# A change to a kernel

A Trainium2 kernel in raw Bass. Each change is traced through the code before it is run; then its result is given, and at the end why.

## The inputs

From the reference program:

~~~python
D_MODEL = 1024
BATCH = 1
SEQ = 256
DEPTH = 2
N_MIXERS = 2
GRID_W = 64
Q_BLOCK = 128
EPS = 1e-6
A_HEAD_DIM = 64
A_N_HEADS = D_MODEL // (2 * A_HEAD_DIM)
A_ROT = A_HEAD_DIM // 4
ROPE_THETA_1D = 500000.0
B_HEAD_DIM = 128
B_N_HEADS = D_MODEL // B_HEAD_DIM
B_N_KV = max(1, B_N_HEADS // 4)
B_GROUP = B_N_HEADS // B_N_KV
ROPE_THETA_AXIAL = 10000.0
D_FF = -(-8 * D_MODEL // (3 * 256)) * 256
N_A_LAYERS = (DEPTH + 1) // 2
N_B_LAYERS = DEPTH // 2
DEPTH_2 = 1
GMLP_WIDTH = 768
GMLP_GROUPS = 4
GMLP_GROUP_DIM = GMLP_WIDTH // GMLP_GROUPS
GMLP_CHUNK = 128
HEAD_DIM = 64
HEADS_PER_GROUP = 4
DILATED_GROUPS = ((128, 1), (512, 4), (2048, 16))
N_ATTN_GROUPS = 3
N_ATTN_HEADS = N_ATTN_GROUPS * HEADS_PER_GROUP
ATTN_WIDTH = N_ATTN_HEADS * HEAD_DIM
ATTN_OUT_WIDTH = HEADS_PER_GROUP * HEAD_DIM
ATTN_BLOCK = 128
ROPE_THETA = 500000.0
ROT_DIM = HEAD_DIM // 4
N_BRANCHES = 2
IN_WIDTH = 2 * GMLP_WIDTH + 3 * ATTN_WIDTH + N_BRANCHES * D_MODEL
D_FF_2 = 2816
def setup_inputs(seed=0):
    out = dict(first_inputs(seed))
    for name, value in second_inputs(seed + 1).items():
        if name != "x":
            out[name + "_2"] = value
    return out
def setup_inputs(seed=0):
    import zlib
    import numpy as np
    out = dict(_drawn_inputs(seed))
    spreads = {}
    factors = {'ada_b': 2.785,
     'norm1_g': 8.0,
     'norm2_g': 5.829,
     'a_lam_q1': 3.585,
     'a_lam_k1': 8.0,
     'a_lam_q2': 8.0,
     'a_subln_g': 8.0,
     'b_qnorm_g': 8.0,
     'b_knorm_g': 8.0,
     'mix_norm_g_2': 4.736,
     'gmlp_norm_g_2': 8.0,
     'ffn_norm_g_2': 10.926,
     'conv_b_2': 31.464,
     'final_norm_g_2': 8.064}
    for name, (base, spread) in spreads.items():
        noise = np.random.default_rng([zlib.crc32(name.encode()), seed]).standard_normal(out[name].shape)
        drawn = base * np.exp(spread * noise) if base else spread * noise
        out[name] = __import__('jax').numpy.asarray(drawn.astype(out[name].dtype))
    for name, factor in factors.items():
        out[name] = (out[name] * factor).astype(out[name].dtype)
    return out
~~~

## The kernel

This version passes the check below. Parts that the changes do not touch are left out, as marked.

~~~python
import math
from contextlib import ExitStack
import numpy as np
import concourse.bass as bass
from concourse import mybir
F32 = mybir.dt.float32
F32R = mybir.dt.float32r
I32 = mybir.dt.int32
ALU = mybir.AluOpType
ACT = mybir.ActivationFunctionType
AX = mybir.AxisListType
P = 128
D = 1024
S = 256
T = S // P
KD = D // P
FF = 2816
KF = FF // P
CH = 512
HC = CH // 2
NCH_FF = FF // HC
EPS = 1e-6
SIDE = 8
VECS = 11
W2_COLS = 5888
LAM_INIT = 0.8 - 0.6 * math.exp(-0.3 * 0)
TWO_PI = 2 * math.pi
ROUND = 1.5 * 2.0 ** 23
QKV_A, WO_A, IN_0, OUT_0, QKV_B, WO_B, IN_1, OUT_1 = 0, 24, 32, 76, 98, 110, 118, 162
IN_C, TAIL_C, BR_A, BR_B, OUT_C, UP_C, DOWN_C, END = 184, 228, 230, 236, 238, 246, 290, 312
RAW = 4
SPL = 6
LOOP = 8
TILES_A = [(c, u) for u0 in (0, 2) for c in range(3) for u in (u0, u0 + 1)] + [(c, u) for c in range(3, 6) for u in range(4)]
BANKS_A = (0, 1, 2, 1, 0, 1)
CHUNK_DONE_A = {7: 0, 9: 1, 11: 2, 15: 3, 19: 4, 23: 5}
BANKS_FREE_A = {12: 2, 20: 4}
ADA_SLOTS = 4
EARLY = 10
VECTORS = 12
def fold_table():
    after = dict(zip(range(16, 36), (6, 8, 9, 11, 12, 14, 15, 16, 18, 19, 20, 22, 23, 24, 26, 27, 28, 28, 29, 29)))
    after.update({36: 30, 37: 30, 38: 31, 39: 31})
    for a0, q0 in ((40, 39), (48, 52), (56, 65), (64, 78)):
        after.update({a0 + n: q0 + n * 4 // 3 for n in range(8)})
    after.update(dict(zip(range(72, 80), (88, 89, 91, 92, 93, 94, 96, 97))))
    after.update(dict(zip(range(80, 88), (98, 99, 104, 105, 114, 115, 116, 117))))
    after.update({88 + n: 130 + 3 * n for n in range(8)})
    return after
FOLD_AFTER = fold_table()
LOAD_BEFORE = {**FOLD_AFTER, 33: 29, 34: 30, 35: 31, 36: 32, 37: 32, 38: 33, 39: 33}
REDUCE_AFTER = {59: 6, 72: 7, 93: 9}
TAKE_AFTER = {68: 6, 81: 7, 99: 9}
GATES = (2, 5, 8, 11)
COLUMN = {g: n for n, g in enumerate(g for g in range(VECTORS) if g not in GATES)}
SHARED_WITH = {4: 0, 6: 4, 7: 6, 9: 7, 10: 3}
QK_STEPS_A = {13: 0, 14: 1, 15: 2, 16: 3, 18: 4, 19: 5, 20: 6, 21: 7}
LEAD, LEAD_EV = 3, 2
SCORE_BANKS_A = (0, 4, 0, 2, 0, 2, 0, 2)
PAIR_BANKS_A = (5, 5, 4, 5)
PV_BANKS_A = (5, 6, 7, 5, 6, 7, 6, 7)
CHUNKS_B = (2, 0, 1)
K_STEP_B, K_SCALE_STEP_B = 3, 5
SKEW = 4
def pieces(o):
    return ((0, 4), (4, 8)) if o == 4 else ((0, 2), (2, 4), (4, 6), (6, 8))
def pieces_done(o, t, p):
    first = sum(2 * len(pieces(n)) for n in range(o))
    return first + (p * T + t + 1 if o == 4 else t * len(pieces(o)) + p + 1)
OLD = {0: 0, 1: 1, 4: 2}
TURNED = {0: 0, 1: 1}
HALF = D // 2
SPATIAL_STEP, QK_STEPS = 26, (28, 29, 30)
Y_STEP, ATT_STEP = 31, 48
SCORE_STEPS, PROBT_STEPS, PV_STEPS = (33, 40), (36, 38, 43, 45), (37, 39, 44, 46)
MASK_STEPS, EXP_STEPS = (33, 34, 40, 41), (34, 36, 41, 43)
def c_bank(c):
    return c % 2 if c < 8 else 0
def first_steps(steps, n):
    return {step: index for step, index in steps.items() if index < n}
def at(const, turn=None, per=0):
    return const if turn is None else const + turn * per
def cols(start, turn, per, size):
    first = start if turn is None else start + turn * per
    return slice(first, first + size)
def program(nc, x_in, c_in, ada_w, ada_b, norm1_g, norm2_g, a_w_qkv, a_w_o, lq1, lk1, lq2, lk2,
            subln_g, b_w_qkv, b_w_o, qnorm_g, knorm_g, f_w_in, f_w_out, final_g, positions,
            mix_g, w_in_c, gmlp_g, w_spatial, b_spatial, w_branch_a, w_branch_b, w_out_c, ffn_g_c,
            w_up_c, conv_w, conv_b, w_down_c, final_g_c, rope_a, rope_b, inv_freq, masks, out):
    ctx = ExitStack()
    with ctx:
        def sem(name):
            return ctx.enter_context(nc.semaphore(name))
        def sb(name, shape, dt=F32):
            return ctx.enter_context(nc.sbuf_tensor(name, shape, dt))
        raw = sb("raw", [P, RAW, 2, CH])
        ada = sb("ada", [P, ADA_SLOTS, 2, CH])
        w_hi = sb("w_hi", [P, SPL, 2, CH], F32R)
        w_lo = sb("w_lo", [P, SPL, 2, CH], F32R)
        h_hi = sb("h_hi", [P, KD, S], F32R)
        h_lo = sb("h_lo", [P, KD, S], F32R)
        x = sb("x", [P, T, D])
        ident = sb("ident", [P, P])
        ones = sb("ones", [P, P])
        vecs = sb("vecs", [P, 237])
        cond = sb("cond", [P, KD])
        half = sb("half", [P, 20])
        mod = sb("mod", [P, 8 * VECTORS])
        gains = sb("gains", [P, KD])
        stat = sb("stat", [P, 188])
        ada_acc = sb("ada_acc", [P, 2, CH])
        gate_row = sb("gate_row", [P, D])
        rope_a_sb = sb("rope_a_sb", [P, T, 2, 16])
        rope_c_sb = sb("rope_c_sb", [P, T, 2, 16])
        w_spT = sb("w_spT", [P, 4, P])
        REG_U = 2 * KF * S * 4
        REG_P = T * W2_COLS * 4
        u_base = nc.sbuf_base
        u_base = (u_base + 63) // 64 * 64
        p_base = u_base + REG_U
        arena = sb("arena", [P, (REG_U + REG_P) // 4 + 16])
        def at_u(name, shape, first, dt=F32):
            return nc.alloc_sbuf_tensor_at(name, shape, dt, offset=u_base + 4 * first)
        def at_p(name, shape, first, dt=F32):
            return nc.alloc_sbuf_tensor_at(name, shape, dt, offset=p_base + 4 * first)
        u_hi = at_u("u_hi", [P, KF, S], 0, F32R)
# ... lines 127 to 152 left out
        hf = at_p("hf", [P, KD, S], 2048)
# ... lines 154 to 171 left out
        c_rows = at_p("c_rows", [KD, P], 11504)
# ... lines 173 to 177 left out
        bank = [ctx.enter_context(nc.psum_tensor(f"bank{n}", [P, CH], F32)) for n in range(8)]
# ... lines 179 to 191 left out
        ada_col = sem("ada_col")
# ... lines 193 to 226 left out
        sc_ok, nmx_ok, exp_ok, wgt_ok, wgt_t, wgt_ev, pv_ok, o_sq, o_ok = (
            sem(n) for n in ("sc_ok", "nmx_ok", "exp_ok", "wgt_ok", "wgt_t", "wgt_ev", "pv_ok", "o_sq", "o_ok"))
# ... lines 229 to 260 left out
        def _(sp):
# ... lines 262 to 317 left out
            for j in range(8):
                load_tall(WO_A + j, a_w_o[0], j)
# ... lines 320 to 363 left out
            for k in range(KD):
# ... lines 365 to 387 left out
        def _(pool):
# ... lines 389 to 393 left out
            nc.gpsimd.affine_select(out=ident[:], in_=ident[:], compare_op=ALU.not_equal, fill=1.0, base=0,
# ... lines 395 to 406 left out
            nc.gpsimd.affine_select(out=w_sp[:], in_=w_sp[:], compare_op=ALU.is_ge, fill=0.0, base=0,
# ... lines 408 to 420 left out
            def root(r, with_y=False):
# ... lines 422 to 425 left out
                for t in range(T):
                    mean, after, mean_y, after_y, first, second = (stat[:, c:c + 1] for c in (
                        MEAN + 2 * t, MEAN + 2 * t + 1, MEAN_Y + 2 * t, MEAN_Y + 2 * t + 1, ROOT + t, ROOT_Y + t))
                    if with_y:
                        pool.wait_ge(part_sx, 2 * t + 2)
                        step(nc.gpsimd.tensor_scalar(first, mean, after, EPS, ALU.add, ALU.add))
# ... lines 432 to 436 left out
                    else:
                        pool.wait_ge(part_sq, 4 * r + 2 * t + 2)
                        step(nc.gpsimd.tensor_scalar(first, mean, after, EPS, ALU.add, ALU.add))
# ... lines 440 to 498 left out
        def _(act):
# ... lines 500 to 513 left out
            def operand(v, column=None):
                for kk in range(4):
                    if v in AFFINE:
                        act.wait_ge(hf_ok, 4 * OLD[v] + kk + 1)
                        nc.scalar.activation(h_hi[:, 2 * kk:2 * kk + 2], hf[:, 2 * kk:2 * kk + 2], ACT.Copy).then_inc(h_hi_ok, 1)
                    else:
                        act.wait_ge(t_done, 4 * TURNED[v] + kk + 1)
                        nc.scalar.activation(h_hi[:, 2 * kk:2 * kk + 2], bank[4 + kk][:].rearrange("p (k s) -> p k s", k=2),
                                             ACT.Copy, scale=1.0 if column is None else column).then_inc(h_hi_ok, 1)
# ... lines 523 to 542 left out
            def part_operand(o, t, p, gain=None, shift=None):
                k0, k1 = pieces(o)[p]
                act.wait_ge(half_t, pieces_done(o, t, p))
                tok = slice(t * P, (t + 1) * P)
                if gain is None:
                    nc.scalar.activation(h_hi[:, k0:k1, tok], bank[4 + 2 * p + t][:].rearrange("p (k s) -> p k s", s=P),
                                         ACT.Copy).then_inc(half_hi, 1)
                    return
                for k in range(k0, k1):
                    part = bank[4 + p][:, k % 2 * S + t * P:k % 2 * S + (t + 1) * P]
                    if shift is None:
                        last = nc.scalar.activation(h_hi[:, k, tok], part, ACT.Copy, scale=gain[:, k:k + 1])
# ... lines 555 to 557 left out
                last.then_inc(half_hi if shift is None else half_f, 1)
            def boundary(r, o, nxt, gain, shift=None):
                first = nxt - SKEW + SPL
# ... lines 561 to 563 left out
                if shift is not None:
# ... lines 565 to 580 left out
            def take_chunk(base, done, c, b, turn=None):
                act.wait_ge(mm_done, at(base + 4 * (c + 1), turn, LOOP))
# ... lines 583 to 588 left out
            def gate(n):
                gate_half(n, 0)
                gate_half(n, 1)
# ... lines 592 to 594 left out
            nc.scalar.activation(cond[:], bank[5][:, 0:KD], ACT.Silu).then_inc(setup, 1)
# ... lines 596 to 609 left out
            def high_0(kk):
                act.wait_ge(hf_ok, kk + 1)
                nc.scalar.activation(h_hi[:, 2 * kk:2 * kk + 2], hf[:, 2 * kk:2 * kk + 2], ACT.Copy).then_inc(h_hi_ok, 1)
# ... lines 613 to 656 left out
            def high_a(p):
                act.wait_ge(t_done, 4 * TURNED[1] + p + 1)
                nc.scalar.activation(h_hi[:, 2 * p:2 * p + 2], bank[PAIR_BANKS_A[p]][:].rearrange("p (k s) -> p k s", k=2),
# ... lines 660 to 681 left out
            for m in range(WO_A, IN_0 - SKEW):
                split(m + SPL)
                if m < WO_A + 2:
                    high_a(2 + m - WO_A)
                if m >= WO_A + 2:
                    gate_half(0, m - WO_A - 2)
            boundary(0, 0, IN_0, gains, mod[:, 24:32])
            def silu(base, f, c, b, turn=None):
                act.wait_ge(mm_done, at(base + 4 * (c + 1), turn, LOOP))
# ... lines 691 to 697 left out
            def feed_forward(base, f, gate_n):
                for j in range(4):
                    split(base + SPL + j)
                silu(base, f, 0, 0)
                for turn in range(5):
                    for j in range(LOOP):
                        if j % 4 == 3:
                            u_high(f, j // 4, j // 4, turn)
                        split(base + 4 + SPL + j, turn)
                        if j % 4 == 3:
                            silu(base, f, 1 + j // 4, 1 - j // 4, turn)
                        if f == 0 and 8 * turn + j in (18, 22):
                            gate_half(gate_n, (8 * turn + j - 18) // 4)
                for k in range(KF - SKEW):
                    if k == 3:
                        u_high(f, NCH_FF - 1, 0)
                    split(base + 4 * NCH_FF + SPL + k)
# ... lines 715 to 751 left out
            def high_b(p):
                act.wait_ge(pv_ok, 8 + p + 1)
                nc.scalar.activation(h_hi[:, 2 * p:2 * p + 2], bank[7][:].rearrange("p (k s) -> p k s", k=2),
# ... lines 755 to 802 left out
            boundary(3, 3, IN_C, vecs[:, MIX_V:MIX_V + KD])
# ... lines 804 to 837 left out
            def y_high(j):
                act.wait_ge(y_t, j + 1)
                to = y_hi[:, 2 * j:2 * j + 2] if j < 3 else h_hi[:, 6:8]
# ... lines 841 to 886 left out
            for m in range(OUT_C, UP_C - SKEW):
                split(m + SPL)
            boundary(4, 5, UP_C, vecs[:, FFN_V:FFN_V + KD])
# ... lines 890 to 921 left out
        def _(v_):
# ... lines 923 to 940 left out
            def fold(a):
                g, k = divmod(a, 8)
                tile, arrived, count = ada_tile(a)
                acc, w = acc_of(g), tile.rearrange("p a n -> p (a n)")
                v_.wait_ge(arrived, count)
# ... lines 946 to 971 left out
            def make_gains(first, g):
                v_.wait_ge(ada_col, COLUMN[g] + 1)
                ve.scalar_tensor_tensor(out=gains[:], in0=mod[:, 8 * g:8 * g + 8], scalar=1.0,
                                        in1=vecs[:, first:first + KD], op0=ALU.add, op1=ALU.mult).then_inc(gain_ok, 1)
            def operand(v, gain=None, shift=None, column=None, then=None):
                def affine(kk):
                    v_.wait_ge(t_done, 4 * TURNED[v] + kk + 1)
                    for k in (2 * kk, 2 * kk + 1):
                        last = ve.tensor_scalar(hf[:, k], bank[4 + kk][:, k % 2 * S:(k % 2 + 1) * S], gain[:, k:k + 1],
                                                0.0 if shift is None else shift[:, k:k + 1], ALU.mult, ALU.add)
                    last.then_inc(hf_ok, 1)
                for kk in range(4):
# ... lines 984 to 990 left out
                    out_, hi = h_lo[:, 2 * kk:2 * kk + 2], h_hi[:, 2 * kk:2 * kk + 2].bitcast(F32)
# ... lines 992 to 994 left out
                    elif column is None:
# ... lines 996 to 1000 left out
                    if then is not None:
                        then(kk)
            def part_residual(r, s, done, t, n, gated=None):
# ... lines 1004 to 1008 left out
                if gated is not None:
# ... lines 1010 to 1026 left out
            def part_operand(o, t, p, gain=None, shift=None):
                k0, k1 = pieces(o)[p]
                n = pieces_done(o, t, p)
                tok = slice(t * P, (t + 1) * P)
                hi, lo = h_hi[:, k0:k1, tok], h_lo[:, k0:k1, tok]
                if shift is not None:
                    v_.wait_ge(half_f, affined[0] + 1)
                    affined[0] += 1
                    ve.tensor_copy(hi, hf[:, k0:k1, tok]).then_inc(half_hi, 1)
                    v_.wait_ge(half_hi, n)
                    ve.tensor_tensor(lo, hf[:, k0:k1, tok], hi.bitcast(F32), ALU.subtract).then_inc(half_lo, 1)
                    return
                v_.wait_ge(half_hi, n)
                if gain is None:
# ... lines 1041 to 1043 left out
                for k in range(k0, k1):
                    last = ve.scalar_tensor_tensor(out=h_lo[:, k, tok], in0=bank[4 + p][:, k % 2 * S + t * P:k % 2 * S + (t + 1) * P], scalar=gain[:, k:k + 1],
                                                   in1=h_hi[:, k, tok].bitcast(F32), op0=ALU.mult, op1=ALU.subtract)
                last.then_inc(half_lo, 1)
            def boundary(r, s, o, nxt, gain, shift=None, gated=None, before=None):
                first = nxt - SKEW + SPL
# ... lines 1050 to 1053 left out
                if before is not None:
# ... lines 1055 to 1073 left out
            def modulate(h):
# ... lines 1075 to 1088 left out
                for kk in (2 * h, 2 * h + 1):
                    v_.wait_ge(h_hi_ok, kk + 1)
                    ve.tensor_tensor(h_lo[:, 2 * kk:2 * kk + 2], hf[:, 2 * kk:2 * kk + 2],
                                     h_hi[:, 2 * kk:2 * kk + 2].bitcast(F32), ALU.subtract).then_inc(h_lo_ok, 1)
# ... lines 1093 to 1126 left out
            def angles():
# ... lines 1128 to 1131 left out
                mid = float(np.float32(TWO_PI - hi)) // 2.0 ** -19 * 2.0 ** -19
                lo = TWO_PI - hi - mid
                for q, quarter in enumerate((math.pi / 2, 0.0)):
# ... lines 1135 to 1139 left out
                    link(ve.scalar_tensor_tensor(out=r, in0=n, scalar=-mid, in1=r, op0=ALU.mult, op1=ALU.add))
# ... lines 1141 to 1189 left out
            def low_a(p):
                v_.wait_ge(h_hi_ok, 4 * OLD[1] + p + 1)
                ve.scalar_tensor_tensor(out=h_lo[:, 2 * p:2 * p + 2], in0=bank[PAIR_BANKS_A[p]][:].rearrange("p (k s) -> p k s", k=2),
                                        scalar=stat[:, MISC + 6:MISC + 7], in1=h_hi[:, 2 * p:2 * p + 2].bitcast(F32),
                                        op0=ALU.mult, op1=ALU.subtract).then_inc(h_lo_ok, 1)
            def scale_a(h):
# ... lines 1196 to 1199 left out
                last.then_inc(o_ok, 1)
# ... lines 1201 to 1227 left out
            for m in range(WO_A, WO_A + 2):
                low_a(2 + m - WO_A)
# ... lines 1230 to 1246 left out
            def feed_forward(base, f):
                for j in range(4):
                    low(base + SPL + j)
                glu(f, 0, 0)
                for turn in range(5):
                    for j in range(LOOP):
                        if j % 4 == 3:
                            u_low(f, j // 4, j // 4, turn)
                        low(base + 4 + SPL + j, turn)
                        if j % 4 == 3:
                            glu(f, 1 + j // 4, 1 - j // 4, turn)
                for k in range(KF - SKEW):
                    if k == 3:
                        u_low(f, NCH_FF - 1, 0)
                    low(base + 4 * NCH_FF + SPL + k)
            feed_forward(IN_0, 0)
            def gains_3():
                make_gains(N1_V + KD, 7)
# ... lines 1265 to 1314 left out
            def low_b(p):
                v_.wait_ge(h_hi_ok, 4 * OLD[4] + p + 1)
                ve.tensor_tensor(h_lo[:, 2 * p:2 * p + 2], bank[7][:].rearrange("p (k s) -> p k s", k=2),
                                 h_hi[:, 2 * p:2 * p + 2].bitcast(F32), ALU.subtract).then_inc(h_lo_ok, 1)
# ... lines 1319 to 1369 left out
            def gains_5():
                take_vector(10)
                make_gains(N2_V + KD, 10)
# ... lines 1373 to 1375 left out
            boundary(3, 3, 3, IN_C, vecs[:, MIX_V:MIX_V + KD], gated=3)
# ... lines 1377 to 1399 left out
            def y_low(j):
                v_.wait_ge(y_hi_ok, j + 1)
                to, hi = (y_lo[:, 2 * j:2 * j + 2], y_hi[:, 2 * j:2 * j + 2]) if j < 3 else (h_lo[:, 6:8], h_hi[:, 6:8])
# ... lines 1403 to 1484 left out
            for m in range(OUT_C, UP_C - SKEW):
                low(m + SPL)
            boundary(4, 5, 5, UP_C, vecs[:, FFN_V:FFN_V + KD])
# ... lines 1488 to 1535 left out
                    ve.scalar_tensor_tensor(out=x[:, t, span], in0=x[:, t, span], scalar=stat[:, ROOT + t:ROOT + t + 1],
                                            in1=row[:, span], op0=ALU.mult, op1=ALU.mult).then_inc(out_ok, 1)
            part_residual(5, 6, END, 0, 0)
            part_residual(5, 6, END, 0, 1)
            part_residual(5, 6, END, 1, 0)
            part_residual(5, 6, END, 1, 1)
            part_out(0)
            part_out(1)
        @block.tensor
        def _(pe):
            mm = nc.tensor.matmul
            def wide(m, u, b, v, turn=None, wait_operand=False, wait_1=None):
                if wait_operand:
                    pe.wait_ge(h_lo_ok, 4 * OLD[v] + u + 1)
                m = at(m, turn, LOOP)
                pe.wait_ge(lo_done, m + 1)
                s = m % SPL
                for t in range(T):
                    if t == 1 and wait_1 is not None:
                        pe.wait_ge(*wait_1)
                    o = bank[2 * b + t][:]
                    for k in range(2):
                        hi, lo = (h[:, 2 * u + k, t * P:(t + 1) * P] for h in (h_hi, h_lo))
                        mm(o, hi, w_hi[:, s, k], start=(u == 0 and k == 0), stop=False)
                        mm(o, hi, w_lo[:, s, k], start=False, stop=False)
                        last = mm(o, lo, w_hi[:, s, k], start=False, stop=(u == 3 and k == 1))
                last.then_inc(mm_done, 1)
            def tall(m, a_hi, a_lo, k, first, last_k, base=0, order=(0, 1), wait_zero=None):
                pe.wait_ge(lo_done, m + 1)
                s = m % SPL
                for n in order:
                    if n == 0 and wait_zero is not None:
                        pe.wait_ge(*wait_zero)
                    for t in range(T):
                        o = bank[base + 2 * n + t][:]
                        hi, lo = (h[:, k, t * P:(t + 1) * P] for h in (a_hi, a_lo))
                        mm(o, hi, w_hi[:, s, n], start=first, stop=False)
                        mm(o, hi, w_lo[:, s, n], start=False, stop=False)
                        last = mm(o, lo, w_hi[:, s, n], start=False, stop=last_k)
                last.then_inc(mm_done, 1)
            def half_tall(m, a_hi, a_lo, k, n, first=False):
                pe.wait_ge(lo_done, m + 1)
                s = m % SPL
                for t in range(T):
                    o = bank[2 * n + t][:]
                    hi, lo = (h[:, k, t * P:(t + 1) * P] for h in (a_hi, a_lo))
                    mm(o, hi, w_hi[:, s, n], start=first, stop=False)
                    mm(o, hi, w_lo[:, s, n], start=False, stop=False)
                    last = mm(o, lo, w_hi[:, s, n], start=False, stop=False)
                if n == 0:
                    last.then_inc(mm_done, 1)
            def first_wide(m0, o, src):
                for t in range(T):
                    for u in range(4):
                        if t == 0 and u == 3:
                            pe.wait_ge(half_lo, pieces_done(o, 0, 3))
                            half_transposes(o, 1, src)
                        pe.wait_ge(half_lo, pieces_done(o, t, u))
                        pe.wait_ge(lo_done, m0 + u + 1)
                        s = (m0 + u) % SPL
                        for k in range(2):
                            hi, lo = (h[:, 2 * u + k, t * P:(t + 1) * P] for h in (h_hi, h_lo))
                            mm(bank[t][:], hi, w_hi[:, s, k], start=(u == 0 and k == 0), stop=False)
                            mm(bank[t][:], hi, w_lo[:, s, k], start=False, stop=False)
                            last = mm(bank[t][:], lo, w_hi[:, s, k], start=False, stop=(u == 3 and k == 1))
                        if t == T - 1:
                            last.then_inc(mm_done, 1)
            def part_tall(m0, a_hi, a_lo, k0, count, t, n, base=0, only=False, last_k=True, wait_low=None, mid=None):
                for j in range(count):
                    if wait_low is not None:
                        wait_low(j)
                    if mid is not None and j == count // 2:
                        mid()
                    pe.wait_ge(lo_done, m0 + j + 1)
                    s = (m0 + j) % SPL
                    out_ = bank[base + 2 * n + t][:]
                    hi, lo = (h[:, k0 + j, t * P:(t + 1) * P] for h in (a_hi, a_lo))
                    mm(out_, hi, w_hi[:, s, n], start=(only and j == 0), stop=False)
                    mm(out_, hi, w_lo[:, s, n], start=False, stop=False)
                    last = mm(out_, lo, w_hi[:, s, n], start=False, stop=(last_k and j == count - 1))
# ... lines 1616 to 1628 stand in the diff
                for h in halves:
                    if o == 4:
                        pe.wait_ge(merge_ok, 2 * h + t + 1)
                    elif o == 5:
                        pe.wait_ge((scaled_a, scaled_d)[h], 2 * 4 + t + 1)
                    else:
                        pe.wait_ge((scaled_a, scaled_d)[h], 2 * o + t + 1)
                    for k in range(4 * h, 4 * h + 4):
                        if o == 4:
                            to = bank[4 + 2 * h + t][:, k % 4 * P:(k % 4 + 1) * P]
                        else:
                            to = bank[4 + k // 2][:, k % 2 * S + t * P:k % 2 * S + (t + 1) * P]
                        last = nc.tensor.transpose(to, src[:, t, k * P:(k + 1) * P], ident[:])
                        if k + 1 in [k1 for k0, k1 in pieces(o)]:
                            last.then_inc(half_t, 1)
            def transposes(v, src):
                for t in range(T):
                    pe.wait_ge((xn0, xn1)[t], TURNED[v] + 1)
                    for kk in range(4):
                        if t == 0 and kk == 3 and v == 7:
                            pe.wait_ge(xn1, TURNED[v] + 1)
                        for k in range(2):
                            last = nc.tensor.transpose(bank[4 + kk][:, k * S + t * P:k * S + (t + 1) * P],
                                                       src[:, t, (2 * kk + k) * P:(2 * kk + k + 1) * P], ident[:])
                        if t == T - 1:
                            last.then_inc(t_done, 1)
            def reduce_vector(g):
                pe.wait_ge(ada_done, 8 * (g + 1))
                if g:
                    pe.wait_ge(ada_col, COLUMN[g])
                for q in range(8):
                    last = mm(sums_of(g)[:, q:q + 1], acc_of(g)[:, q * P:(q + 1) * P], ones[:, 0:1], start=True, stop=True)
                last.then_inc(ada_red, 1)
            def reduce_after(m):
                if m in REDUCE_AFTER:
                    reduce_vector(REDUCE_AFTER[m])
            def gate(n, h):
                g = GATES[n]
                if h == 0:
                    pe.wait_ge(ada_done, 8 * (g + 1))
                if 2 * n + h:
                    pe.wait_ge(gate_ok, 2 * n + h)
                mm(bank[7][:], ones[:], acc_of(g)[:, h * CH:(h + 1) * CH], start=True, stop=True).then_inc(gate_mm, 1)
            pe.wait_ge(const_ok, 4)
            pe.wait_ge(c_load, 16)
            nc.tensor.transpose(bank[5][:, 0:KD], c_rows[:], ident[0:KD, 0:KD]).then_inc(setup_t, 1)
            transposes(0, xn)
            pe.wait_ge(vec_in, 16 * VECS)
            nc.tensor.transpose(bank[1][:, 0:53], stage_v[0:53, 0, :], ident[0:53, 0:53])
            nc.tensor.transpose(bank[1][:, CONV_V:CONV_V + 88], stage_v[0:88, 1, :], ident[0:88, 0:88])
            nc.tensor.transpose(bank[1][:, ADAB_V:ADAB_V + 96], stage_v[0:96, 2, :], ident[0:96, 0:96]).then_inc(setup_t, 1)
            reduce_vector(0)
            def tile_a(m):
                c, u = TILES_A[m]
                wide(QKV_A + m, u, BANKS_A[c], 0, wait_operand=True)
            for m in range(8):
                if m == 4:
                    pe.wait_ge(raw_x, 4)
                tile_a(m)
                if m == 4:
                    reduce_vector(1)
                if m == 7:
                    pe.wait_ge(setup_p, 1)
                    for g in range(4):
                        last = nc.tensor.transpose(bank[7][:, g * P:(g + 1) * P], w_sp[:, g], ident[:])
                    last.then_inc(setup_t, 1)
            def qk_transposes(n, f):
                if n >= 4:
                    pe.wait_ge(qk_a, n - 3)
                for k in range(2):
                    for t in range(T):
                        last = nc.tensor.transpose(bank[4 + n % 4][:, k * S + t * P:k * S + (t + 1) * P],
                                                   proj[:, t, (2 * f + k) * P:(2 * f + k + 1) * P], ident[:])
                last.then_inc(qk_t, 1)
            def scores_a(i):
                if i == 0:
                    pe.wait_ge(qk_a, 5)
                    pe.wait_ge(evac, 5)
                if i == 1:
                    pe.wait_ge(qk_a, 6)
                if i == 2:
                    pe.wait_ge(qk_a, 8)
                if i == 3:
                    pe.wait_ge(evac, 6)
                if i >= 2:
                    pe.wait_ge(exp_ok, i - 1)
                for t in range(T):
                    for c in range(2):
                        last = mm(bank[SCORE_BANKS_A[i] + c][:, t * S:(t + 1) * S], qkT[64 * c:64 * c + 64, i, t * P:(t + 1) * P],
                                  qkT[64 * c:64 * c + 64, 8 + i, :], start=True, stop=True)
                last.then_inc(sc_ok, 1)
            for m in range(8, 24):
                if m in QK_STEPS_A:
                    n = QK_STEPS_A[m]
                    if n == 0:
                        pe.wait_ge(evac, 3)
                    pe.wait_ge(rope_ok, n // 4 + 1)
                    qk_transposes(n, n)
                if m in BANKS_FREE_A:
                    pe.wait_ge(evac, BANKS_FREE_A[m])
                if m in (21, 22):
                    scores_a(m - 21)
                tile_a(m)
            scores_a(2)
            NH = 8
            def pair_a(p):
                pe.wait_ge(o_ok, (4, 4, 6, 8)[p])
                if p == 2:
                    pe.wait_ge(wgt_ev, 8)
                if p in (1, 3):
                    pe.wait_ge(h_lo_ok, 4 * OLD[1] + (p + 1) // 2)
                for t in range(T):
                    for k in range(2):
                        last = nc.tensor.transpose(bank[PAIR_BANKS_A[p]][:, k * S + t * P:k * S + (t + 1) * P],
                                                   att[:, t, (2 * p + k) * P:(2 * p + k + 1) * P], ident[:])
                last.then_inc(t_done, 1)
            def turn_a(h):
                pe.wait_ge(wgt_ok, h + 1)
                if h == 0:
                    pe.wait_ge(exp_ok, 2)
                if h:
                    pe.wait_ge(wgt_ev, h)
                for t in range(T):
                    for k in range(2):
                        last = nc.tensor.transpose(bank[4][:, k * S + t * P:k * S + (t + 1) * P],
                                                   wgt[:, h % 2, t, k * P:(k + 1) * P], ident[:])
                last.then_inc(wgt_t, 1)
            def times_v_a(h):
                pe.wait_ge(wgt_ev, h + 1)
                if h >= 3:
                    pe.wait_ge(o_ok, h - 2 if h < 6 else h - 1)
                for t in range(T):
                    for k in range(2):
                        last = mm(bank[PV_BANKS_A[h]][:, t * P:(t + 1) * P], wgtT[:, h % 2, k, t * P:(t + 1) * P],
                                  proj[:, k, 2048 + h * P:2048 + (h + 1) * P], start=(k == 0), stop=(k == 1))
                last.then_inc(pv_ok, 1)
            def out_a(k):
                if k == 0:
                    pe.wait_ge(exp_ok, NH)
                pe.wait_ge(h_lo_ok, 4 * OLD[1] + k // 2 + 1)
                tall(WO_A + k, h_hi, h_lo, k, k == 0, False)
            for i in range(2, NH + 1):
                if 3 <= i < NH:
                    scores_a(i)
                turn_a(i - 2)
                if i == NH:
                    pair_a(0)
                if i >= 3:
                    times_v_a(i - 3)
            turn_a(7)
            out_a(0)
            pair_a(1)
            out_a(1)
            times_v_a(6)
            times_v_a(7)
# ... lines 1784 to 1793 stand in the diff
                pe.wait_ge(u_ok, at(NCH_FF * f + c + 1, turn, 2))
                for k in range(2):
                    for t in range(T):
                        last = nc.tensor.transpose(bank[4 + b][:, k * S + t * P:k * S + (t + 1) * P],
                                                   act_u[:, b, t, k * P:(k + 1) * P], ident[:])
                last.then_inc(u_t, 1)
            def feed_forward(base, f, v, gate_n, then):
                first_wide(base, v, xn)
                for turn in range(5):
                    for j in range(LOOP):
                        if j % 4 == 3:
                            u_transpose(f, j // 4, j // 4, turn)
                        wide(base + 4 + j, j % 4, 1 - j // 4, v, turn)
                        reduce_after(base + 4 + 8 * turn + j)
                        if f == 0 and 8 * turn + j in (16, 20):
                            gate(gate_n, (8 * turn + j - 16) // 4)
                down = base + 4 * NCH_FF
                pe.wait_ge(u_lo_ok, NCH_FF * f + 1)
                for n in (1, 0):
                    if n == 0:
                        pe.wait_ge(u_ok, NCH_FF * (f + 1))
                    for k in range(2):
                        half_tall(down + k, u_hi, u_lo, k, n, first=k == 0)
                reduce_after(down)
                reduce_after(down + 1)
                for k in range(2, KF - SKEW):
                    if k == 3:
                        u_transpose(f, NCH_FF - 1, 0)
                    if k % 2 == 0:
                        pe.wait_ge(u_lo_ok, NCH_FF * f + k // 2 + 1)
                    tall(down + k, u_hi, u_lo, k, False, False, order=(1, 0))
                    reduce_after(down + k)
                    if f == 1 and k in (14, 17):
                        gate(gate_n, (k - 14) // 3)
                pe.wait_ge(u_lo_ok, NCH_FF * (f + 1))
                last_tall(down + KF - SKEW, u_hi, u_lo, KF - SKEW, mid=then)
            feed_forward(IN_0, 0, 0, 1, lambda: half_transposes(1, 0, xn))
            def pair_transposes_b(src, b):
                for k in range(2):
                    for t in range(T):
                        last = nc.tensor.transpose(bank[b][:, k * S + t * P:k * S + (t + 1) * P],
                                                   src[:, t, k * P:(k + 1) * P], ident[:])
                last.then_inc(qk_t, 1)
            def keys_b():
                pe.wait_ge(rope_ok, 3)
                pair_transposes_b(proj[:, :, 1024:1280], 4)
            def queries_b(p):
                pe.wait_ge(rope_ok, 3 + p + 1)
                if p >= 2:
                    pe.wait_ge(wgt_ev, 8 + 2 * p - 2)
                pair_transposes_b(turned[:, :, 2 * p:2 * p + 2].rearrange("p t h d -> p t (h d)"), 4 + (2 * p + 1 if p == 0 else 2 * p) % 3)
            def scores_b(i):
                pe.wait_ge(qk_d, (1, 1, 2, 3)[i // 2])
                pe.wait_ge(qk_a, 9 if i < 2 else 10)
                if i >= 3:
                    pe.wait_ge(wgt_ev, 8 + i - 2)
                for t in range(T):
                    last = mm(bank[4 + i % 3][:, t * S:(t + 1) * S], qkT[:, i, t * P:(t + 1) * P], qkT[:, 8 + i // 4, :],
                              start=True, stop=True)
                last.then_inc(sc_ok, 1)
            def prob_transposes_b(h):
                pe.wait_ge(wgt_ok, 8 + h + 1)
                for t in range(T):
                    for k in range(2):
                        last = nc.tensor.transpose(bank[4 + h % 3][:, k * S + t * P:k * S + (t + 1) * P],
                                                   prob_b[:, h % 2, t, k * P:(k + 1) * P], ident[:])
                last.then_inc(wgt_t, 1)
            def times_v_b(p):
                if p == 0:
                    pe.wait_ge(gate_ok, 6)
                else:
                    pe.wait_ge(h_lo_ok, 4 * OLD[4] + p)
                for h in (2 * p, 2 * p + 1):
                    pe.wait_ge(wgt_ev, 8 + h + 1)
                    v0 = 1280 + h // 4 * P
                    for k in range(2):
                        last = mm(bank[7][:, h % 2 * S:h % 2 * S + S], proj[:, k, v0:v0 + P], probT_b[:, h % 2, k],
                                  start=(k == 0), stop=(k == 1))
                last.then_inc(pv_ok, 1)
            def tall_b(k):
# ... lines 1874 to 1876 left out
                tall(WO_B + k, h_hi, h_lo, k, k == 0, False)
            first_wide(QKV_B, 1, xn)
            for m in range(4, 8):
                wide(QKV_B + m, m % 4, 1, 3)
                reduce_after(QKV_B + m)
                if m == 4:
                    gate(2, 0)
# ... lines 1884 to 1887 left out
            gate(2, 1)
# ... lines 1889 to 1918 left out
            for t in range(T):
                for n in range(2):
                    last = part_tall(WO_B + KD - SKEW, h_hi, h_lo, KD - SKEW, SKEW, t, n, 0,
                                     mid=(lambda: half_transposes(2, 0, xn)) if (t, n) == (T - 1, 1) else None,
# ... lines 1923 to 1925 left out
                    if (t, n) == (0, 1):
                        reduce_vector(10)
# ... lines 1928 to 1990 left out
            for m in range(24, 47):
# ... lines 1992 to 2014 left out
                elif m < 46:
# ... lines 2016 to 2019 left out
                    for t in range(T):
# ... lines 2021 to 2023 left out
                        for k in range(4):
                            hi, lo = (h[:, 4 * j + k, t * P:(t + 1) * P] for h in (h_hi, h_lo))
# ... lines 2026 to 2041 left out
            for n in range(2):
                for t in range(T):
                    last = part_tall(BR_B, h_hi, h_lo, 6, 2, t, n, 4, True)
# ... lines 2045 to 2049 left out
            for t in range(T):
                for n in range(2):
                    pe.wait_ge(half_lo, pieces_done(4, t, 0))
                    part_tall(OUT_C, h_hi, h_lo, 0, SKEW, t, n, only=True, last_k=False)
# ... lines 2054 to 2058 left out
            last_tall(OUT_C + SKEW, h_hi, h_lo, SKEW, mid=lambda: half_transposes(5, 0, xn))
# ... lines 2060 to 2074 left out
            for k in range(KF - SKEW):
# ... lines 2076 to 2082 left out
            last_tall(DOWN_C + KF - SKEW, u_hi, u_lo, KF - SKEW)
# ... lines 2084 to 2117 left out
~~~

## The check

Each version is built for the chip and then run in the instruction-level simulator with its race detector on. The run must end, and the outputs must be finite and agree with the reference within bounds. A version can fail by a data race, a semaphore race, a deadlock, NaN or inf, wrong values, a read of memory that it has not written, or a refusal by the build. The simulator fills memory that was never written with NaN and refuses most reads of bytes that still belong to an earlier tile.

## Change 1, to the kernel above

~~~diff
--- before.py
+++ after.py
@@ -1616,13 +1616,15 @@
                     if (t, n) == (T - 1, 1):
                         last.then_inc(mm_done, 1)
                 return last
-            def last_tall(m0, a_hi, a_lo, k0, count=SKEW, base=0, only=False, between=None, mid=None, wait_low=None):
+            def last_tall(m0, a_hi, a_lo, k0, count=SKEW, base=0, only=False, between=None, mid=None, wait_low=None, after_first=None):
                 for t in range(T):
                     for n in range(2):
                         last = part_tall(m0, a_hi, a_lo, k0, count, t, n, base, only, wait_low=wait_low,
                                          mid=mid if (t, n) == (T - 1, 1) else None)
                         if (t, n) != (T - 1, 1):
                             last.then_inc(part_mm, 1)
+                        if (t, n) == (0, 0) and after_first is not None:
+                            after_first()
                         if (t, n) == (0, 1) and between is not None:
                             between()
             def half_transposes(o, t, src, halves=(0, 1)):
@@ -1784,10 +1786,11 @@
             pair_a(2)
             out_a(2)
             out_a(3)
+            reduce_vector(3)
             pair_a(3)
-            reduce_vector(3)
             gate(0, 0)
-            last_tall(WO_A + KD - SKEW, h_hi, h_lo, KD - SKEW, between=lambda: (gate(0, 1), reduce_vector(4)),
+            last_tall(WO_A + KD - SKEW, h_hi, h_lo, KD - SKEW, between=lambda: reduce_vector(4),
+                      after_first=lambda: gate(0, 1),
                       mid=lambda: half_transposes(0, 0, xn),
                       wait_low=lambda j: pe.wait_ge(h_lo_ok, 4 * OLD[1] + 2 + j // 2 + 1))
             def u_transpose(f, c, b, turn=None):
~~~

### Trace

1. The hunks.
 - Hunk 1: `last_tall` gains `after_first=None`, called after part (t,n)=(0,0). Callers that omit it are unchanged.
 - Hunk 2, first move: `reduce_vector(3)` goes ahead of `pair_a(3)`. It touches `sums_of(3)`, `acc_of(3)`, `ada_done`, `ada_col` and `ada_red`.
 - Hunk 2, second move: `gate(0, 1)` goes from after (0,1) to after (0,0). It touches bank 7, `gate_ok` and `gate_mm`. `reduce_vector(4)` stays after (0,1).

2. Can moved `gate(0, 1)` hang? It waits `gate_ok >= 1`, from ACT's `gate_half(0, 0)` at m=26, after `split(30)`, `high_a(2)`, `split(31)`, `high_a(3)` and `split(32)`. Slot 32%6 was last used by tile 26, so that split needs `mm_done` 27, given by `out_a(2)`. `high_a(3)` needs `pair_a(3)`, which is earlier on PE. Nothing there needs part (0,1).

3. Does it overwrite bank 7 too early? `pe.wait_ge(gate_ok, 1)` guards the half-0 read. Parts (0,0) to (1,1) write banks 0, 2, 1, 3. Its source `acc_of(2)` was complete at the `ada_done` 24 wait in `gate(0, 0)`. This half of the change closes.

4. Can moved `reduce_vector(3)` hang? It waits `ada_done >= 32`, so fold 31 must be done; FOLD_AFTER[31] = 27. Which step is 27: the tile being prepared, or the one being consumed? Fold 39 is after 31. Were that the consumption loop, it would follow `low(37)`, which needs `mm_done` 32, given only at the end of `last_tall`; yet `reduce_vector(4)` inside `last_tall` waits `ada_done` 40, and the earlier version would hang. So 27 means `low(27)`, needing `mm_done` 22 and itself required by `out_a(3)` through `lo_done` 28. No dependence on `pair_a(3)` shows. `ada_col >= 2` concerns vector 1, reduced at m=4; its taker is in left-out lines. No cycle appears.

5. Which bank is `sums_of(3)`? Its definition is left out, but the earlier order narrows it.
 - Banks 0 to 3 hold the open WO_A groups. `mm(sums_of(g)..., start=True)` would clear their written-bits over the bank, as the Trainium skill's PSUM page states, so the later `start=False` matmuls would lose the sum.
 - Bank 5 was just written by `pair_a(3)` (PAIR_BANKS_A[3]=5), and no wait for its readers preceded the reduce.
 - Bank 4 holds `pair_a(2)`. `out_a(3)` waits only `h_lo_ok` 4+1+1 = 6; that bank's `low_a(2)` gives 7.
 - Bank 7 is fully rewritten by `gate(0, 0)` right after the reduce; its only wait is `ada_done` 24, since 2n+h is 0, so the sums would be lost.
 - Bank 6 remains. It also fits the feed-forward loop, where wide tiles use 0 to 3, `u_transpose` 4 and 5, and the gate 7.

6. Who else uses bank 6 here? PV_BANKS_A[6] = 6, so `times_v_a(6)` writes bank 6 columns 0 to 255, read after `pv_ok` by the head normalisation that ends in `o_ok`. Head 6 is released at `o_ok` 7. In the earlier order `pair_a(3)` waited `o_ok` (4,4,6,8)[3] = 8 before the reduce.

7. What does PE wait on now between `times_v_a(6)` and the reduce?
 - `times_v_a(7)`: `wgt_ev` 8, `o_ok` 6.
 - `pair_a(2)`: `o_ok` 6, `wgt_ev` 8.
 - `out_a(2)` and `out_a(3)`: `h_lo_ok` 6, `lo_done` 27 and 28.
 - The reduce: `ada_done` 32, `ada_col` 2.

 None counts head 6's release. `o_ok` 6 covers heads 0 to 5 only.

8. Could `h_lo_ok` 6 imply it through VectorE order? That needs `low_a(1)` placed after the head-6 `scale_a`; those lines are left out. `pair_a(1)` precedes `times_v_a(6)` on PE, and `pair_a(3)` waits both `h_lo_ok` 6 and `o_ok` 8 separately, which suggests `low_a(1)` comes first. The same holds for fold 31, tied to the early `low(27)`. The implied order is possible but not shown.

9. Would separate columns help? No. The PSUM page says that a TensorE write and a VectorE or ScalarE access in one bank and quadrant collide even at disjoint columns. The reduce writes all 128 partitions. Overlapping columns would be a plain write over unread head output too.

10. Remaining place: `reduce_vector(4)` still follows `pair_a(3)`, hence `o_ok` 8, and waits `ada_col` 3. It is ordered as before.

11. Weighing: `gate(0, 1)` is sound and no deadlock appears. The fault expected first is the moved reduce writing bank 6 while head 6's attention output is still read, since the `o_ok` 8 wait now comes later. The forecast is a data race; the doubt lies in the unseen `sums_of` and VectorE order.

Verdict before the run: it fails with a data race (chance of passing: 27 in 100).

### Result

The version failed with a data race.

~~~text
PsumBankConflict: PSUM bank conflict (core 0): PE WRITE(bank6) and the earlier Activation READ(bank6) both use PSUM bank 6, partitions 0-31, and nothing orders them: the earlier instruction is Activation instruction #131 and engine PE is only synchronized with Activation instructions through #129.
Prior Instruction I-1483 : ACT Activation out=[dt.float32@att_56_set+1792:[[2048, 128], [1, 128]], dt.float32@stat_set+13:[[188, 128], [1, 1]]] in=[dt.float32@bank6_set+128:[[512, 128], [1, 128]], 0, dt.float32@stat_set+161:[[188, 128], [1, 1]], 0] func=ActivationFunctionType.Square  update:S[o_sq]++1
Current Instruction I-5596 :  PE Matmult wait:S[ada_col]>=2 out=[dt.float32@bank6_set:[[512, 128], [1, 1]]] in=[dt.float32@ones_set:[[128, 128], [1, 1]], dt.float32@ada_row_85_set:[[1024, 128], [1, 128]]] start_tensor_calc=True stop_tensor_calc=True tile_size=(128, 128) tile_position=(0, 0) 
~~~

## Trying a fix

Steps 5 to 7 found it: I-5596, with its wait `ada_col` >= 2, is the moved `reduce_vector(3)` writing bank 6. I-1483, the Square that updates `o_sq`, still reads head 6 there. The reduce must wait for `o_ok` 7; `pair_a(3)` can keep its own 8.

~~~diff
--- before.py
+++ after.py
@@ -1787,4 +1787,5 @@
             out_a(2)
             out_a(3)
+            pe.wait_ge(o_ok, 7)
             reduce_vector(3)
             pair_a(3)
~~~

`times_v_a(6)` waits `o_ok` 5 to reuse head 4's bank 6, so count 7 should release head 6 there. Its `pv_ok` is given earlier on PE, and the passing order waited for 8 before this reduce, so no cycle is added. The moved `gate(0, 1)` keeps `gate_ok` 1. The remaining risk is a second ordering fault, or a release that likely sits in left-out VectorE lines and counts differently. Chance of passing: 91 in 100.

The patched version passed the check.

The run confirms that `o_ok` 7 orders the reduce behind head 6's reads of bank 6 and that the added wait does not deadlock; the patched version was not run on a chip. The patch cures the fault and keeps both moves. It gives up the overlap of `reduce_vector(3)` with the reads of head 6, but does not wait for head 7, which `pair_a(3)` still does. The increment `last.then_inc(o_ok, 1)` is printed in `scale_a`, but the rest of its body and its calls are left out; that count 7 releases head 6 is read from the waits in `times_v_a` and borne out by the run. Putting `reduce_vector(3)` back behind `pair_a(3)` would restore the order too, but would take back that move.

## Why change 1 failed

The deciding rule is in the Trainium skill's PSUM page: a TensorE write and a ScalarE read of one bank and quadrant need ordering, even at disjoint columns. Before the change, the wait for `o_ok` 8 in `pair_a(3)` stood ahead of the reduce and supplied that order. On a chip an overlap raises a collision error and mostly gives the reader wrong data. Whether the two would overlap in time on a chip was not tested.

The trace in hindsight. Steps 6 and 7 decided it, and both hold. Step 5 reached bank 6 by elimination, since `sums_of` is left out; the message confirms it. Step 8 left open whether VectorE order covers the reads; the message, which has PE synchronized with Activation only through #129, settles that it does not. Step 9 fits the reported pair, columns 0 and 128. Step 4's reading of `FOLD_AFTER` rests on left-out loops; the patched version ran to its end, which bears out its conclusion that the moved reduce does not hang.

To carry over. When a matmul into a shared scratch bank is moved ahead of another PE step, list the waits that step carried and check that the remaining ones still cover every earlier ScalarE or VectorE access to that bank in the quadrants the matmul writes, at any column.
